# A change to a kernel

A Trainium2 kernel in raw Bass. Each change is traced through the code before it is run; then its result is given, and at the end why.

## The inputs

From the reference program:

~~~python
D_MODEL = 1024
BATCH = 1
SEQ = 512
DEPTH = 1
HEAD_DIM = 64
N_HEADS_NSA = 8
N_KV_NSA = 2
GROUP_NSA = N_HEADS_NSA // N_KV_NSA
N_HEADS_DIL = 8
ROPE_THETA = 500000.0
ROPE_DIM = HEAD_DIM // 4
CMP_BLOCK = 32
CMP_STRIDE = 16
CMP_HIDDEN = 256
SLC_BLOCK = 64
SLC_TOPK = 16
WIN_NSA = 512
DIL_CONFIGS = ((128, 1), (512, 4), (2048, 16))
BAND_BLOCK = 128
SLC_CHUNK = 64
N_EXPERTS = 32
TOP_K = 4
D_FF = D_MODEL
SWIGLU_LIMIT = 7.0
SWIGLU_ALPHA = 1.702
RMS_EPS = 1e-6
NEG_INF = -1e30
FORCE_SCORE = 1e9
Q_NSA = N_HEADS_NSA * HEAD_DIM
KV_NSA = N_KV_NSA * HEAD_DIM
Q_DIL = N_HEADS_DIL * HEAD_DIM
MIX_WIDTH = Q_NSA + Q_DIL
IN_WIDTHS = (Q_NSA, KV_NSA, KV_NSA, KV_NSA, KV_NSA, KV_NSA, KV_NSA, 3 * N_HEADS_NSA, Q_DIL, Q_DIL, Q_DIL)
IN_WIDTH = sum(IN_WIDTHS)
IN_SPLITS = tuple(int(s) for s in np.cumsum(IN_WIDTHS)[:-1])
SCALE = HEAD_DIM ** -0.5
kernel_name = "hybrid_nsa_dilated_moe_layer"
_drawn_inputs = setup_inputs
def setup_inputs(seed: int = 0) -> dict:
    key = jax.random.key(seed)
    ks = jax.random.split(key, 26)
    f32 = jnp.float32
    L = DEPTH
    def nrm(k, shape, scale):
        return jax.random.normal(k, shape, f32) * scale
    def gain(k, shape):
        return 1.0 + 0.05 * jax.random.normal(k, shape, f32)
    start = jax.random.randint(ks[2], (BATCH, 1), 0, 2048, jnp.int32)
    return {
        "x": nrm(ks[0], (BATCH, SEQ, D_MODEL), 1.0),
        "c": nrm(ks[1], (BATCH, D_MODEL), 1.0),
        "positions": start + jnp.arange(SEQ, dtype=jnp.int32)[None, :],
        "w_ada": nrm(ks[3], (L, D_MODEL, 6 * D_MODEL), D_MODEL ** -0.5),
        "b_ada": nrm(ks[4], (L, 6 * D_MODEL), 0.02),
        "g_pre_mix": gain(ks[5], (L, D_MODEL)),
        "g_post_mix": gain(ks[6], (L, D_MODEL)),
        "g_pre_ffn": gain(ks[7], (L, D_MODEL)),
        "g_post_ffn": gain(ks[8], (L, D_MODEL)),
        "w_in": nrm(ks[9], (L, D_MODEL, IN_WIDTH), D_MODEL ** -0.5),
        "cmp_pos": nrm(ks[10], (L, CMP_BLOCK, HEAD_DIM), 0.1),
        "w_cmp_k1": nrm(ks[11], (L, CMP_BLOCK * HEAD_DIM, CMP_HIDDEN), (CMP_BLOCK * HEAD_DIM) ** -0.5),
        "w_cmp_k2": nrm(ks[12], (L, CMP_HIDDEN, HEAD_DIM), CMP_HIDDEN ** -0.5),
        "w_cmp_v1": nrm(ks[13], (L, CMP_BLOCK * HEAD_DIM, CMP_HIDDEN), (CMP_BLOCK * HEAD_DIM) ** -0.5),
        "w_cmp_v2": nrm(ks[14], (L, CMP_HIDDEN, HEAD_DIM), CMP_HIDDEN ** -0.5),
        "g_out_nsa": gain(ks[15], (L, Q_NSA)),
        "g_out_dil": gain(ks[16], (L, Q_DIL)),
        "w_o": nrm(ks[17], (L, MIX_WIDTH, D_MODEL), MIX_WIDTH ** -0.5),
        "w_router": nrm(ks[18], (L, D_MODEL, N_EXPERTS), D_MODEL ** -0.5),
        "b_router": nrm(ks[19], (L, N_EXPERTS), 0.01),
        "w_up": nrm(ks[20], (L, N_EXPERTS, D_MODEL, 2 * D_FF), D_MODEL ** -0.5),
        "b_up": nrm(ks[21], (L, N_EXPERTS, 2 * D_FF), 0.02),
        "w_down": nrm(ks[22], (L, N_EXPERTS, D_FF, D_MODEL), D_FF ** -0.5),
        "b_down": nrm(ks[23], (L, N_EXPERTS, D_MODEL), 0.02),
    }
def setup_inputs(seed=0):
    import zlib
    import numpy as np
    out = dict(_drawn_inputs(seed))
    spreads = {}
    factors = {'b_up': 6.024, 'b_down': 8.0}
    for name, (base, spread) in spreads.items():
        noise = np.random.default_rng([zlib.crc32(name.encode()), seed]).standard_normal(out[name].shape)
        drawn = base * np.exp(spread * noise) if base else spread * noise
        out[name] = __import__('jax').numpy.asarray(drawn.astype(out[name].dtype))
    for name, factor in factors.items():
        out[name] = (out[name] * factor).astype(out[name].dtype)
    return out
~~~

## The kernel

This version passes the check below. Parts that the changes do not touch are left out, as marked.

~~~python
from contextlib import ExitStack
import numpy as np
import concourse.bass as bass
from concourse import mybir
ALU = mybir.AluOpType
ACT = mybir.ActivationFunctionType
AX = mybir.AxisListType
F32 = mybir.dt.float32
BF16 = mybir.dt.bfloat16
I32 = mybir.dt.int32
U32 = mybir.dt.uint32
P = 128
SEQ = 512
D = 1024
NT = SEQ // P
KT = D // P
HD = 64
N_EXP = 32
TOP_K = 4
# ... lines 20 to 23 left out
TILE = 4096
# ... lines 25 to 28 left out
MAX_CH = 104
N_CYC = 10
N_PART = 4 * N_CYC + 2
# ... lines 32 to 43 left out
def shape_constants():
# ... lines 45 to 51 left out
        mult = (dist >= 0) * ((dist <= 128).astype(int) + (dist % 4 == 0) + (dist % 16 == 0))
# ... lines 53 to 68 left out
    t[:, C_I96:C_I96 + MAX_CH + 1] = np.arange(MAX_CH + 1)[None]
# ... lines 70 to 75 left out
def hybrid_layer(nc, a, out):
# ... lines 77 to 84 left out
    xn2_d = nc.dram_tensor("xn2_rows", (4 * SEQ, D // 4), F32).ap()
    x2_d = nc.dram_tensor("x2_rows", (SEQ, D), F32).ap()
    y_d = nc.dram_tensor("slot_rows", (MAX_CH * SLOTS, D), F32).ap()
    bias_d = nc.dram_tensor("bias_parts", (N_EXP, 36, D // 4), BF16).ap()
    gbf_d = nc.dram_tensor("gain_row", (P, D), F32).ap()
    mod_d = nc.dram_tensor("mod_rows", (2, D), F32).ap()
    with ExitStack() as ctx:
        W_ALL = 53200
        arena = ctx.enter_context(nc.sbuf_tensor("arena", [P, W_ALL], F32))
        ps = ctx.enter_context(nc.psum_tensor("ps", [P, 8, 512], F32))
        def sem(name):
            return ctx.enter_context(nc.semaphore(name))
        def take(at, *shape, parts=P, dt=F32):
            n = int(np.prod(shape))
            v = arena[0:parts, at:at + (n if dt in (F32, I32, U32) else n // 2)]
            if dt != F32:
                v = v.bitcast(dt)
            if len(shape) > 1:
                names = "abcd"[:len(shape)]
                v = v.rearrange(f"p ({' '.join(names)}) -> p {' '.join(names)}",
                                **{k: s for k, s in zip(names[1:], shape[1:])})
            return v
# ... lines 107 to 111 left out
        tiles = [[take((6 * par + n) * TILE, *((2, 2 * D) if n < 4 else (4, D))) for n in range(6)]
                 for par in range(2)]
        PRE_AT, KEEP_AT = 10 * TILE, 12 * TILE
        stage = [take(0, NT, 512), take(2048, NT, 512)]
        xn = take(0, NT, D)
# ... lines 117 to 121 left out
        yrows = take(26624, NT, D)
# ... lines 123 to 125 left out
        xs = take(36864, NT, D)
# ... lines 127 to 130 left out
        ygain = [take(24576, 2, D), take(30720, 2, D)]
# ... lines 132 to 136 left out
        bias_f = take(4096, 3 * D // 4)
        bias_b = take(26624, 3, 3 * D // 4, dt=BF16)
        gbf = take(6144, D)
# ... lines 140 to 146 left out
        ident = ck[:, C_ID:C_ID + P]
        bsel = put(3, 4, SLOTS, dt=BF16)
        ab2 = put(16)
        ctab = put(3 * N_PART + 1, parts=1, dt=I32)
        fin = put(20)
        c_act = fin[:, 0:KT]
        biasw = put(4, D // 4, dt=BF16)
        gidx_all, slot_i, gk = put(MAX_CH, dt=I32), put(16, dt=I32), put(NT, TOP_K)
# ... lines 155 to 162 left out
        ybuf = put(D)
# ... lines 164 to 209 left out
        at_pos = [take(R_AT + 982 + 21 * n, N_PART, parts=32, dt=BF16) for n in range(2)]
        before_pos = [take(R_AT + 1024 + 22 * n, N_PART + 2, parts=32, dt=BF16) for n in range(2)]
        n_b = [take(R_AT + 1068 + 64 * n, P, parts=32, dt=BF16) for n in range(2)]
        xgT_words, turned_words = [v.rearrange("p k s -> p (k s)") for v in (xgT, turned)]
        flat_e, over = [xgT_words[:, P * n:P * (n + 1)].rearrange("p (i e) -> p i e", e=32) for n in range(2)]
        off, jump, first_n = [turned_words[:, 32 * n:32 * (n + 1)] for n in range(3)]
        prod = take(R_AT + 1280, 16, 32)
        flatk, chunk_of, slot_of = [take(R_AT + 1792 + 16 * n, 16) for n in range(3)]
        gsum = take(R_AT + 1848, NT)
        in_slot = take(R_AT + 2064, 16, SLOTS, dt=BF16)
        in_chunk, tok_chunk = [take(R_AT + 2320 + 832 * n, 16, MAX_CH, dt=BF16) for n in range(2)]
        picked = take(R_AT + 1856, NT, MAX_CH, parts=32, dt=BF16)
# ... lines 222 to 228 stand in the diff
                (("ada", 8), 1), (("ada", 9), 0), (("ada", 10), 1), (("ada", 11), 0), (("in", 4), 1), (("c1", 0), 2),
                (("in", 5), 0), (("wo", 0), 0), (("wo", 1), 1)]
        ADA_AT = {m: n for n, m in enumerate((0, 2, 1, 3, 4, 5, 6, 7, 8, 9, 10, 11))}
        at_ring = {item: n for n, (item, slot) in enumerate(RING)}
        IN_COLS = [(0, 512), (512, 1024), (1024, 1304), (1304, 1816), (1816, 2328), (2328, 2840)]
        def ring_view(n):
            (kind, m), slot = RING[n]
            v = ring[slot]
            if kind == "c1":
                return v.rearrange("p (m n) -> p m n", n=256)
            w = IN_COLS[m][1] - IN_COLS[m][0] if kind == "in" else 512
# ... lines 240 to 256 left out
        consts_in, x_in, vec_in, c_in, pos_in, bias_in, wr_in, wv_in = [
            sem(n) for n in ("consts_in", "x_in", "vec_in", "c_in", "pos_in", "bias_in", "wr_in",
                               "wv_in")]
        ring_in = [sem("ring_in0"), sem("ring_in1"), sem("ring_in2")]
        ada_ps, gb_sb = [sem(n) for n in ("ada_ps", "gb_sb")]
        row_turn = sem("row_turn")
        mod_copied, mod_out, mod_in = sem("mod_copied"), sem("mod_out"), sem("mod_in")
        bconst, repl_ready, bias_split, bias_out = [sem(n) for n in ("bconst", "repl_ready", "bias_split", "bias_out")]
        vt_ps, vt_sb, row_sb, modc_ps, modc_sb = [sem(n) for n in ("vt_ps", "vt_sb", "row_sb", "modc_ps", "modc_sb")]
        chain = sem("dve_chain")
        silu_e, silu_ready, trig_in, trig_ready = [sem(n) for n in ("silu_e", "silu_ready", "trig_in", "trig_ready")]
        sumsq, ms_ready, root_ready = [sem(n) for n in ("sumsq", "ms_ready", "root_ready")]
        xn_ready, tile_tr, ev_dve, ev_act = [sem(n) for n in ("xn_ready", "tile_tr", "ev_dve", "ev_act")]
        pj_ps, pj_ev, roped, tg_ps, tg_ev, ab_ready = [
            sem(n) for n in ("pj_ps", "pj_ev", "roped", "tg_ps", "tg_ev", "ab_ready")]
        blk_ready, blk_zero, hid_u, gel_in, gel_out, hid_ready, hid_tr, hid_sb, cv_ps, cv_sb = [
            sem(n) for n in ("blk_ready", "blk_zero", "hid_u", "gel_in", "gel_out", "hid_ready", "hid_tr",
                             "hid_sb", "cv_ps", "cv_sb")]
        sc_ps, sc_in, sc_exp, pc_ready, pc_tr, pc_sb = [
            sem(n) for n in ("sc_ps", "sc_in", "sc_exp", "pc_ready", "pc_tr", "pc_sb")]
        qk_done, neg_ready, exp_done, scl_ready, scaled_act, scaled_pool = [
            sem(n) for n in ("qk_done", "neg_ready", "exp_done", "scl_ready", "scaled_act", "scaled_pool")]
        tr_done, pt_dve, pt_act, pv_done, o_ev, o_sq = [
            sem(n) for n in ("tr_done", "pt_dve", "pt_act", "pv_done", "o_ev", "o_sq")]
        sq_added, osum_ps, orstd_ready, y_nsa, y_sum, yg_ready = [
            sem(n) for n in ("sq_added", "osum_ps", "orstd_ready", "y_nsa", "y_sum", "yg_ready")]
        diag_ready, diag_ps, wo_ps, x2_ready, x2_out, xn2_out, logit_ps, mask_ready, count_ps, ctab_ready = [
            sem(n) for n in ("diag_ready", "diag_ps", "wo_ps", "x2_ready", "x2_out", "xn2_out", "logit_ps",
                             "mask_ready", "count_ps", "ctab_ready")]
        gx_in, gx_out = sem("gx_in"), sem("gx_out")
        tile_in = [[sem(f"tile_in{par}{n}") for n in range(6)] for par in range(2)]
        tile_used = [sem(f"tile_used{n}") for n in range(6)]
        gbf_out, x2_back, idx_moved, act_turn, picked_sb, spread_ps = [
            sem(n) for n in ("gbf_out", "x2_back", "idx_moved", "act_turn", "picked_sb", "spread_ps")]
        order_sb, order_ps = [sem(n) for n in ("order_sb", "order_ps")]
        SCALED, ABOVE, AT_RANK, LATER, TABLES = 1, 2, 3, 4, 5
        RANK, POS, OFF, LISTS = 1, 2, 3, 4
        biasw_in = [sem(f"biasw_in{n}") for n in range(4)]
        pick_ready, pick_ps, idx_ready, gathered, xg_turned, xgT_ready = [
            sem(n) for n in ("pick_ready", "pick_ps", "idx_ready", "gathered", "xg_turned", "xgT_ready")]
        glu_ready, sig_ready, act_ready, y_ready, turn = [
            sem(n) for n in ("glu_ready", "sig_ready", "act_ready", "y_ready", "pool_turn")]
        actT_ready = [sem("actT_ready0"), sem("actT_ready1")]
# ... lines 300 to 307 stand in the diff
            return 4 + t if t < NT else t % 2
        GROUPS = [("qraw", j) for j in range(4)] + [("qrot", j) for j in range(4)] + \
                 [("dup", j) for j in range(6)] + [("kwin", j) for j in range(2)] + \
                 [("qdil", j) for j in range(4)] + [("kdil", j) for j in range(4)]
        at_group = {g: n for n, g in enumerate(GROUPS)}
        NORM_X, NORM_O = range(2)
        SQ_X, SQ_ALL = 4, 4 + 3 * NT
        def y_norm(i):
            return 3 + 2 * i, SQ_X + 3 * i + 2
        def h_norm(i):
            return 4 + 2 * i, SQ_X + 3 * i + 3
        NORM_ALL = 2 + 2 * NT
        ORD, NCH, FIRST = 0, N_PART, 2 * N_PART
# ... lines 321 to 328 left out
        def _(sp):
# ... lines 330 to 344 left out
            def load_rows():
                by_place = a["b_ada"][:, 3 * D:5 * D].rearrange("l (z p j) -> p (l z) j", z=2, p=P)
# ... lines 347 to 355 left out
            for n, ((kind, m), slot) in enumerate(RING):
# ... lines 357 to 376 left out
                if (kind, m) == ("in", 5):
                    sp.wait_ge(gb_sb, 2)
# ... lines 379 to 385 left out
            def load_tile(n, par, e):
                part = w_up[n] if n < 4 else w_dn[n - 4]
                src = part[:, bass.ds(e, 1)] if not isinstance(e, int) else part[:, e:e + 1]
                sp.dma_start(take((6 * par + n) * TILE, TILE), src.rearrange("p e n -> p (e n)"))\
# ... lines 390 to 414 left out
            def of_place(table, q, lo, hi):
                return sp.value_load(ctab[0:1, bass.ds(q + table, 1)] if not isinstance(q, int)
                                     else ctab[0:1, q + table:q + table + 1], min_val=lo, max_val=hi)
# ... lines 418 to 432 left out
            def load_expert(q, done, par, slot):
                e = of_place(ORD, q, 0, N_EXP - 1)
                used = of_place(FIRST, done, 1, MAX_CH)
                if par:
                    load_bias(slot, e)
                for n in range(6):
                    sp.wait_ge(tile_used[n], used)
                    if not par and n == 4:
                        load_bias(slot, e)
                    load_tile(n, par, e)
            with sp.Fori(0, N_CYC) as cyc:
                load_expert(cyc * 4 + 2, cyc * 4 + 1, 1, 1)
# ... lines 445 to 451 stand in the diff
                sp.wait_ge(fin_dve, i + 1)
                sp.dma_start(out[i * P:(i + 1) * P, :], yg[i][2]).then_inc(out_done, 16)
            sp.wait_ge(out_done, 16 * NT)
        @block.gpsimd
        def _(pool):
            pool.wait_ge(ring_in[0], 32)
            pool.dma_start(bias_f[:, 0:512], a["b_up"][0].rearrange("e (h n) -> (e h) n", h=4)).then_inc(bias_in, 16)
            pool.dma_start(bias_f[:, 512:768], a["b_down"][0].rearrange("e (h n) -> (e h) n", h=4)).then_inc(bias_in, 16)
            pool.memset(onesb, 1.0).then_inc(bconst, 1)
            pool.memset(ones_f, 1.0).then_inc(bconst, 1)
            pool.memset(biasw, 0.0).then_inc(bconst, 1)
# ... lines 463 to 481 left out
            pool.tensor_copy(identb, ident).then_inc(bconst, 1)
# ... lines 483 to 508 left out
            for i in range(NT):
                pool.tensor_scalar(repl[0:32, i].rearrange("p (g s) -> p g s", g=4), bc(ident[0:32, 0:32], 1, 4),
# ... lines 511 to 520 left out
            total = pool.value_load(ctab[0:1, FIRST + N_PART:FIRST + N_PART + 1], min_val=N_PART, max_val=MAX_CH - 3)
            last = pool.value_load(ctab[0:1, FIRST + N_PART - 1:FIRST + N_PART], min_val=N_PART - 1, max_val=MAX_CH - 4)
            early = [pool.snap(((last + (3 - n)) // 4) * 16 + 16) for n in range(4)]
# ... lines 524 to 532 left out
            def fetch(i, k, done):
                n = TOP_K * i + k
                pool.indirect_dma_start(yg[i][k], None, y_d, bass.IndirectOffsetOnAxis(slot_i[:, n:n + 1], 0))\
# ... lines 536 to 539 left out
            for i in range(NT):
                for k in range(TOP_K - 1):
                    fetch(i, k, fin_in[i])
# ... lines 543 to 548 left out
        def _(act_e):
# ... lines 550 to 555 left out
            def square(src, col, before):
                act_e.activation(junk, src, ACT.Square, accum_out=st[:, 0, col:col + 1]).then_inc(sumsq, 1)
                act_e.wait_ge(sumsq, before + 1)
            act_e.wait_ge(c_in, 16)
            act_e.activation(ctmp[:, 0, :], cvec, ACT.Exp, scale=-1.0).then_inc(silu_e, 1)
            act_e.wait_ge(silu_ready, 1)
            act_e.wait_ge(x_in, 16 * NT)
            for i in range(NT):
                act_e.activation(xn[:, i, :], xs[:, i, :], ACT.Square, accum_out=st[:, 0, i:i + 1])\
                    .then_inc(sumsq, 1)
            root(NORM_X)
            for half in range(2):
                act_e.wait_ge(ab_ready, half + 1)
                for kt in (4 * half + 1, 4 * half + 3):
                    act_e.wait_ge(tile_tr, TILE_H + kt + 1)
                    act_e.activation(hT[:, kt, :], ps[:, TURN_BANK[kt], :], ACT.Identity, bias=ab1[:, 8 + kt:9 + kt],
                                     scale=ab1[:, kt:kt + 1]).then_inc(ev_act, 1)
            def proj_evac(n):
                for i in range(NT):
# ... lines 575 to 581 left out
                    if n == 0 or n == 3 or n == 4:
# ... lines 583 to 586 left out
                        act_e.activation(stage[1 if n == 4 else 0][:, i, :], b, ACT.Copy).then_inc(pj_ev, 1)
                    elif n == 1:
                        if i == 0:
                            act_e.wait_ge(bias_split, 5)
                        for dup in range(2):
                            act_e.activation(kdup[:, i, :, dup, :], b[:, 0:384].rearrange("p (g d) -> p g d", d=HD),
                                             ACT.Copy)
                        act_e.activation(v_slc[:, i, :], b[:, 384:512], ACT.Copy).then_inc(pj_ev, 1)
                    elif n == 2:
                        for dup in range(2):
                            act_e.activation(
                                stage[1][:, i, 0:256].rearrange("p (g u d) -> p g u d", g=2, u=2)[:, :, dup, :],
                                b[:, 0:128].rearrange("p (g d) -> p g d", d=HD), ACT.Copy)
                        act_e.activation(v_win[:, i, :], b[:, 128:256], ACT.Copy)
                        act_e.activation(sg[:, i, :], b[:, 256:280], ACT.Exp, scale=-1.0).then_inc(pj_ev, 1)
                    else:
                        act_e.activation(v_dil[:, i, :], b, ACT.Copy).then_inc(pj_ev, 1)
# ... lines 604 to 609 left out
            def gelu(i):
                if i == 2:
                    act_e.wait_ge(hid_u, 1)
                    act_e.activation(gel_u, ps[:, 3, 0:256], ACT.Copy).then_inc(gel_in, 1)
                    act_e.wait_ge(gel_in, 2)
                    act_e.activation(gel_e, gel_t, ACT.Exp, scale=-2.0 * float(np.sqrt(2.0 / np.pi)))\
# ... lines 616 to 628 left out
            def scale_first(u):
                act_e.wait_ge(scl_ready, u + 1)
                for n, (i, at) in enumerate(units[u][2]):
                    pb = probs[:, u % 4, 0, span(i, at)]
                    ins = act_e.activation(pb, pb, ACT.Copy, scale=scl[:, u % 4, 2 * n:2 * n + 1])
# ... lines 634 to 639 left out
            def mod_part(m):
# ... lines 641 to 644 left out
                act_e.activation(mod_row, ps[0:1, 2, :], ACT.Copy).then_inc(mod_copied, 1)
                act_e.wait_ge(mod_copied, n + 1)
# ... lines 647 to 661 left out
            for u, (ty, pr, rows) in enumerate(units):
                if ty == N_DIL:
# ... lines 664 to 666 left out
                    act_e.activation(pT[:, u % 2, 0, 0:w], ps[:, 4, 0:w], ACT.Copy).then_inc(pt_act, 1)
# ... lines 668 to 678 left out
            for i in range(NT):
                for n in range(2):
# ... lines 681 to 683 left out
                    act_e.activation(half, ps[:, t % 2 * 2, :], ACT.Copy, scale=orstd[:, i:i + 1]).then_inc(y_nsa, 1)
# ... lines 685 to 688 left out
                act_e.activation(xn2[:, i, :], xs[:, i, :], ACT.Square, accum_out=st[:, 5, i:i + 1]).then_inc(sumsq, 1)
                act_e.wait_ge(tile_tr, TILE_2 + 2 * i + 2)
                act_e.activation(hT[:, 4:8, i * P:(i + 1) * P], ps[:, 5, :].rearrange("p (k q) -> p k q", q=P), ACT.Copy)\
# ... lines 692 to 694 left out
            act_e.activation(gk, gk, ACT.Exp).then_inc(gx_out, 1)
            act_e.activation(actT[:, 0, 0, 0:16], ab2, ACT.Sigmoid).then_inc(y_ready, 1)
            act_e.wait_ge(ctab_ready, 1)
            total = act_e.value_load(ctab[0:1, FIRST + N_PART:FIRST + N_PART + 1], min_val=1, max_val=MAX_CH - 3)
            with act_e.Fori(0, (total + 3) // 4) as four:
                for n in range(4):
                    c = four * 4 + n
                    for y in range(2):
                        act_e.wait_ge(glu_ready, c * 2 + y + 1)
                        act_e.activation(sw_s[:, y], sw_g[:, y], ACT.Sigmoid, scale=ALPHA).then_inc(sig_ready, 1)
                    act_e.wait_ge(tile_used[5], c + 1)
                    act_e.wait_ge(written[n], four * 16 + 16)
                    act_e.sem_inc(act_turn, 1)
                    mine = ybuf[SLOTS * n:SLOTS * (n + 1), :]
                    for g in range(4):
                        ins = act_e.activation(mine[:, 256 * g:256 * (g + 1)], ps[32 * g:32 * g + 32, 5, 0:256], ACT.Copy)
                    ins.then_inc(y_ready, 1)
                    act_e.wait_ge(y_ready, c + 2)
                    act_e.sem_inc(act_turn, 1)
                    act_e.dma_start(y_d[bass.ds(c * SLOTS, SLOTS), :], mine).then_inc(written[n], 16)
            act_e.activation(fin[:, 16:17], gk[:, 0, 0:1], ACT.Sqrt)
            def tail_square(i):
                act_e.wait_ge(y_tail, i + 1)
                act_e.activation(yg[i][3].rearrange("p (h n) -> p h n", h=2), y_ps[i], ACT.Square, accum_out=fin[:, i:i + 1]).then_inc(sumsq, 1)
# ... lines 719 to 729 stand in the diff
            def link(ins):
                links[0] += 1
                ins.then_inc(chain, 1)
                v.wait_ge(chain, links[0])
            def rstd(norm, n, width):
                ss, ms, rt_, r, t = [st[:, row, 0:n] for row in range(5)]
                v.wait_ge(sumsq, SQ_X)
                v.tensor_scalar(ms, ss, 1.0 / width, EPS, ALU.mult, ALU.add).then_inc(ms_ready, 1)
                v.wait_ge(root_ready, norm + 1)
                link(v.reciprocal(r, rt_))
                link(v.tensor_tensor(t, r, r, ALU.mult))
# ... lines 741 to 743 left out
            def rstd_of(place, sums, col):
                k, squares = place
                ms, rt_, r, t = [st[:, row, col:col + 1] for row in range(1, 5)]
                v.wait_ge(sumsq, squares)
                if len(sums) == 2:
                    link(v.tensor_tensor(sums[0], sums[0], sums[1], ALU.add))
                v.tensor_scalar(ms, sums[0], 1.0 / D, EPS, ALU.mult, ALU.add).then_inc(ms_ready, 1)
# ... lines 751 to 787 left out
            rstd(NORM_X, 4, D)
# ... lines 789 to 855 left out
            def gain_diag(m, half, n):
                if n:
                    v.wait_ge(diag_ps, n)
                for q in range(4):
                    kt = 4 * half + q
                    col = (16, 40)[m] + kt
                    ins = v.tensor_scalar(diag[:, q, :], ident, modc[:, col:col + 1], None, ALU.mult)
                ins.then_inc(diag_ready, 1)
            def gain_evac(m, half, n):
                v.wait_ge(diag_ps, n + 1)
                v.tensor_copy((gbm, gbf)[m][:, half * 512:(half + 1) * 512], ps[:, GAIN_BANK[n], :]).then_inc(gb_sb, 1)
                v.wait_ge(gb_sb, n + 1)
# ... lines 868 to 1032 left out
            def route(i):
# ... lines 1034 to 1038 left out
                ins = v.tensor_tensor(gk[:, i, :], top8[:, i, 0:TOP_K], top8[:, i, 0:1].broadcast_to([P, TOP_K]),
# ... lines 1040 to 1099 left out
            for n in range(2):
                v.tensor_scalar(at_pos[n], const(C_I96, N_PART)[0:32], at, 2.0 * n, ALU.subtract, ALU.is_equal)
                ins = v.tensor_scalar(before_pos[n][:, 0:N_PART + 1], const(C_I96, N_PART + 1)[0:32], at, 2.0 * n,
# ... lines 1103 to 1108 left out
            v.tensor_copy(ctab, ps[0:1, 4, 0:3 * N_PART + 1]).then_inc(ctab_ready, 1)
# ... lines 1110 to 1120 left out
            chunks = const(C_I96, MAX_CH)
            v.tensor_tensor(in_chunk[:, 4:16], bc(chunks, 1, 12), bc(chunk_of[:, 4:16], 2, MAX_CH), ALU.is_equal)\
                .then_inc(pick_ready, 1)
            link(v.tensor_tensor(in_chunk[:, 0:4], bc(chunks, 1, 4), bc(chunk_of[:, 0:4], 2, MAX_CH), ALU.is_equal))
# ... lines 1125 to 1128 left out
            link(v.tensor_reduce(gsum, gk, AX.X, ALU.add))
            link(v.reciprocal(gsum, gsum))
            v.tensor_tensor(gk, gk, bc(gsum, 2, TOP_K), ALU.mult)
            v.wait_ge(pick_ps, 1)
            v.tensor_copy(picked, ps[0:32, 3, 0:NT * MAX_CH].rearrange("p (i c) -> p i c", c=MAX_CH))\
                .then_inc(picked_sb, 1)
            v.wait_ge(spread_ps, 1)
            v.tensor_scalar(gidx_all, ps[:, 2, 0:MAX_CH], ck[:, C_QUART:C_QUART + 1], None, ALU.add)\
# ... lines 1137 to 1144 left out
            link(v.tensor_tensor(keep, gk, is_last, ALU.mult))
            link(v.tensor_reduce(far_gate, keep, AX.X, ALU.add))
            for row, top in ((slots4, far), (gk, far_gate)):
# ... lines 1148 to 1165 left out
            total = v.value_load(ctab[0:1, FIRST + N_PART:FIRST + N_PART + 1], min_val=1, max_val=MAX_CH - 3)
            BASE = links[0]
            PER = 5
            with v.Fori(0, total) as c:
# ... lines 1170 to 1194 left out
                v.wait_ge(tile_used[3], c + 1)
                shift_rows()
            assert n_in[0] == PER
            for n in range(6):
                v.memset(act[:, 0, n:n + 1], 0.0).then_inc(glu_ready, 1)
            tail = [0]
            def tstep(ins):
                tail[0] += 1
                ins.then_inc(tail_chain, 1)
                v.wait_ge(tail_chain, tail[0])
            def add_row(i, k):
                return v.scalar_tensor_tensor(out=yg[i][0], in0=yg[i][k], scalar=gk[:, i, k:k + 1], in1=yg[i][0],
# ... lines 1207 to 1216 stand in the diff
            v.wait_ge(x2_back, 32)
            def gained(i):
                return v.tensor_tensor(yg[i][1].rearrange("p (h n) -> p h n", h=2), y_ps[i],
                                       gbf_fin.rearrange("p (h n) -> p h n", h=2), ALU.mult)
            def final_rstd(k, lo, hi):
                ms, r, t = [fin[:, at + lo:at + hi] for at in (4, 8, 12)]
                v.wait_ge(root_ready, NORM_ALL + k)
                tstep(v.reciprocal(r, r))
                tstep(v.tensor_tensor(t, r, r, ALU.mult))
                tstep(v.tensor_tensor(t, t, ms, ALU.mult))
                tstep(v.tensor_scalar(t, t, -0.5, 1.5, ALU.mult, ALU.add))
                tstep(v.tensor_tensor(r, r, t, ALU.mult))
            def mean_square(lo, hi):
                v.tensor_scalar(fin[:, 4 + lo:4 + hi], fin[:, lo:hi], 1.0 / D, EPS, ALU.mult, ALU.add).then_inc(ms_ready, 1)
# ... lines 1231 to 1251 stand in the diff
            pe.wait_ge(vec_in, 16 * 8)
            pe.transpose(ps[:, 7, 0:88], vr, ident[0:88, 0:88])
            pe.transpose(ps[:, 7, 128:144], cposr, ident[0:16, 0:16]).then_inc(vt_ps, 1)
            pe.wait_ge(silu_ready, 1)
            def arrived(item):
                n = at_ring[item]
                pe.wait_ge(ring_in[RING[n][1]], 16 * (len(before_in_slot(n)) + 1))
                return ring_view(n)
            def ada(n):
                w = arrived(("ada", n))
                if n:
# ... lines 1263 to 1268 left out
            def ada_t(n):
                row = mrow[:, ADA_AT[n] % 2, :]
                pe.wait_ge(row_sb, ADA_AT[n] + 1)
                total = ck[:, C_SEL4:C_SEL4 + 1] if n < PE_ADA else ones_f[:, 0:1]
                if 6 <= n < 10:
                    if n > 6:
                        pe.wait_ge(mod_copied, n - 6)
                    ins = pe.matmul(ps[0:1, 2, :], total, row, start=True, stop=True)
                else:
                    for q in range(4):
                        ins = pe.matmul(ps[:, 3, 4 * n + q:4 * n + q + 1], row[:, q * P:(q + 1) * P],
                                        total, start=True, stop=True)
                ins.then_inc(modc_ps, 1)
            def turn_tiles(part):
                for kt in part:
                    if kt >= 6:
                        pe.wait_ge((ev_dve, ev_act)[kt % 2], 3)
                    for i in range(NT):
                        if kt == 0:
                            pe.wait_ge(xn_ready, i + 1)
                        ins = pe.transpose(ps[:, TURN_BANK[kt], i * P:(i + 1) * P], xn[:, i, kt * P:(kt + 1) * P], ident)
# ... lines 1290 to 1294 left out
            ada_t(0)
            ada_t(2)
            turn_tiles((4, 5))
            def first_projection():
                w = arrived(("in", 0))
                for i in range(NT):
                    for kt in range(4):
# ... lines 1302 to 1305 left out
                        if i == 3 and kt == 1:
                            ada_t(3)
                    if i == 1:
                        ada(1)
                    if i == 2:
                        ada_t(1)
                        ada(3)
                for kt in (4, 5):
                    pe.wait_ge((ev_dve, ev_act)[kt % 2], 3)
                    for i in range(NT):
                        pe.matmul(ps[:, pj_bank(i), :], hT[:, kt, i * P:(i + 1) * P], w[:, kt, :],
                                  start=False, stop=False)
                    if kt == 4:
                        turn_tiles((6, 7))
                for i in range(NT):
                    for kt in (6, 7):
                        if i == 0:
                            pe.wait_ge((ev_dve, ev_act)[kt % 2], 4)
# ... lines 1324 to 1332 stand in the diff
                for i in range(NT):
                    t = PJ[n] + i
                    if t >= NT + 2:
                        pe.wait_ge(pj_ev, t - 1)
                    for kt in range(KT):
                        ins = pe.matmul(ps[:, pj_bank(t), 0:width], hT[:, kt, i * P:(i + 1) * P], w[:, kt, :],
                                        start=(kt == 0), stop=(kt == KT - 1))
                    ins.then_inc(pj_ps, 1)
                    if i in between:
                        between[i]()
            def turn_group(g):
                kind, j = GROUPS[g]
                if g >= 4:
                    pe.wait_ge(tg_ev, g - 3)
                for i in range(NT):
                    if kind == "dup":
                        src = kdup[:, i, j].rearrange("p u d -> p (u d)")
                    else:
                        buf = stage[{"qraw": 0, "qrot": 0, "kwin": 1, "qdil": 0, "kdil": 1}[kind]]
                        src = buf[:, i, j * P:(j + 1) * P]
                    ins = pe.transpose(ps[:, 4 + g % 4, i * P:(i + 1) * P], src, ident)
                ins.then_inc(tg_ps, 1)
            def turn_groups(lo, hi):
                for g in range(lo, hi):
                    turn_group(g)
            def gain_product(n, bank_free):
                pe.wait_ge(diag_ready, n + 1)
                pe.wait_ge(*bank_free)
                for q in range(4):
# ... lines 1362 to 1368 stand in the diff
                pe.wait_ge(modc_sb, 3)
                for m in range(16):
                    pe.matmul(ps[0:64, 3, 0:256], blk[:, m, 0:2, :], wk[:, m, :], start=(m == 0), stop=(m == 15))
# ... lines 1372 to 1377 stand in the diff
                for j in range(2):
                    ins = pe.transpose(ps[:, 2, j * P:(j + 1) * P], gel_u[:, j * P:(j + 1) * P], ident)
                ins.then_inc(hid_tr, 1)
            def compressed():
                pe.wait_ge(hid_sb, 1)
                pe.wait_ge(wr_in, 112)
                for j in range(2):
                    pe.matmul(ps[:, 3, 0:64], w2k[:, j].rearrange("p u d -> p (u d)"), hidT[:, j, 0:64],
                              start=(j == 0), stop=(j == 1))
                for g in range(2):
                    for j in range(2):
                        ins = pe.matmul(ps[:, 3, 64 + g * HD:64 + (g + 1) * HD],
                                        hidv[:, j, g].rearrange("p r c -> p (r c)"), w2v[:, j, :],
                                        start=(j == 0), stop=(j == 1))
                ins.then_inc(cv_ps, 1)
            first_projection()
            pe.wait_ge(bconst, ONES)
            project(1, {0: lambda: ada_t(4), 2: lambda: ada_t(5), 3: lambda: ada_t(6)})
            pe.wait_ge(pj_ev, PJ[0] + NT)
            turn_groups(0, 4)
            project(2, {3: lambda: ada_t(7)})
            pe.wait_ge(roped, 1)
# ... lines 1400 to 1409 stand in the diff
                pe.wait_ge(cv_sb, 1)
                pe.wait_ge(bconst, BCONST)
                pe.wait_ge(tg_ev, at_group[("qdil", 3)] + 1)
                for i in range(NT):
                    rhs = bc(cm_b[:, 32 * i:32 * (i + 1)], 1, 8)
                    pe.matmul(ps[:, 4 + i // 2, (i % 2) * 256:(i % 2 + 1) * 256], identb, rhs, start=(i % 2 == 0),
                              stop=False, skip_group_check=True)
                for pair in range(4):
                    for i in range(NT):
                        at = (i % 2) * 256 + pair * 64
                        ins = pe.matmul(ps[:, 4 + i // 2, at:at + 64], qraw[:, pair, i * P:(i + 1) * P],
                                        kcT[:, pair // 2].rearrange("p u c -> p (u c)"), start=False, stop=(pair == 3),
# ... lines 1422 to 1442 left out
            def first_scores():
                pe.wait_ge(cv_sb, 1)
                pe.wait_ge(gb_sb, 2)
                qk(0)
                gain_product(3, (gb_sb, 3))
            project(5, {0: compressed_scores, 1: lambda: gain_product(2, (tg_ev, 20)), 2: first_scores})
            pe.wait_ge(roped, 5)
            pe.wait_ge(sc_in, 1)
            pe.wait_ge(gb_sb, 4)
# ... lines 1452 to 1459 left out
            def turn(u):
# ... lines 1461 to 1464 left out
                for h in range(2):
                    for kb in range(width(u) // P):
                        cols = slice(kb * P, (kb + 1) * P)
                        ins = pe.transpose(ps[:, 4 + h, cols], probs[:, u % 4, h, cols], ident)
                ins.then_inc(tr_done, 1)
            def turn_compressed(g):
# ... lines 1471 to 1473 left out
                for i in range(NT):
                    ins = pe.transpose(ps[:, 7, i * P:(i + 1) * P], p_cmp[:, i, g * P:(g + 1) * P], ident)
# ... lines 1476 to 1529 left out
            def turn_x2(i):
# ... lines 1531 to 1536 left out
                for half in range(2):
                    for k in range(4):
                        ins = pe.transpose(ps[:, 4 + half, k * P:(k + 1) * P], xs[:, i, 4 * half + k:D:KT], ident)
# ... lines 1540 to 1595 left out
            pe.matmul(ps[0:1, 4, ORD:ORD + N_PART], expb[0:32, 0:1], at_pos[0], start=True, stop=True)
            for n in range(2):
                pe.matmul(ps[0:1, 4, NCH:NCH + N_PART], n_b[n][:, 0:1], at_pos[n], start=(n == 0), stop=(n == 1))
            for n in range(2):
                ins = pe.matmul(ps[0:1, 4, FIRST:FIRST + N_PART + 1], n_b[n][:, 0:1], before_pos[n][:, 0:N_PART + 1],
# ... lines 1601 to 1604 left out
            for i in range(1, NT):
                for k in range(TOP_K):
                    n = TOP_K * i + k
                    pe.matmul(ps[0:32, 3, MAX_CH * i:MAX_CH * (i + 1)], in_slot[:, n, :], in_chunk[:, n, :],
                              start=(k == 0), stop=(k == TOP_K - 1))
            pe.wait_ge(pick_ready, 2)
            for n in range(16):
                ins = pe.matmul(ps[0:32, 3, 0:MAX_CH], in_slot[:, n, :], tok_chunk[:, n, :], start=(n == 0), stop=(n == 15))
# ... lines 1613 to 1616 left out
            for i in range(NT):
                ins = pe.matmul(ps[:, 2, 0:MAX_CH], repl[0:32, i, :], picked[:, i, :], start=(i == 0),
                                stop=(i == NT - 1))
            ins.then_inc(spread_ps, 1)
            for _ in range(40):
                pe.matmul(ps[:, 0, 0:P], ident, ident, start=True, stop=True)
            pe.wait_ge(idx_ready, 1)
            pe.wait_ge(ctab_ready, 1)
            def part(q, par, slot, loads, bias_loads):
                def of_part(table, lo, hi):
                    at = ctab[0:1, q + table:q + table + 1] if isinstance(q, int) else ctab[0:1, bass.ds(q + table, 1)]
                    return pe.value_load(at, min_val=lo, max_val=hi)
                chunks = of_part(NCH, 1, 16)
                first = of_part(FIRST, 0, MAX_CH)
                with pe.Fori(0, chunks) as j:
# ... lines 1632 to 1635 left out
                    for y, n in UP_ORDER:
                        if y == 0:
                            pe.wait_ge(tile_in[par][n], loads)
                        for k in range(2):
                            for g in range(4):
                                at = y * D + 256 * g
# ... lines 1642 to 1644 left out
                        if y:
                            ins.then_inc(tile_used[n], 1)
# ... lines 1647 to 1655 left out
                    for y in range(2):
# ... lines 1657 to 1660 left out
                                ins = pe.matmul(out_of(5, g), actT[:, y, k, :],
                                                tiles[par][4 + y][:, k, 256 * g:256 * (g + 1)],
                                                start=False, stop=(y == 1 and k == 3))
                        ins.then_inc(tile_used[4 + y], 1)
            part(0, 1, 2, 16, 16)
            part(1, 0, 0, 16, 16)
            pe_only = bass.OrderedEngineSet([pe.engine])
            with nc.Fori(0, N_CYC, engines=pe_only, hint_back_edge=True) as cyc:
                part(cyc * 4 + 2, 1, 1, cyc * 32 + 32, cyc * 16 + 16)
                part(cyc * 4 + 3, 0, 0, cyc * 16 + 16, cyc * 16 + 16)
                part(cyc * 4 + 4, 1, 3, cyc * 32 + 48, cyc * 16 + 16)
                part(cyc * 4 + 5, 0, 0, cyc * 16 + 32, cyc * 16 + 32)
# ... lines 1673 to 1682 stand in the diff
                for h in range(2):
# ... lines 1684 to 1697 stand in the diff
def kernel(**inputs):
    import concourse.bacc as _bacc
    from concourse.bass_utils import run_bass_kernel_spmd as _run
    nc = _bacc.Bacc("TRN2", target_bir_lowering=False, num_devices=1)
    arrays, args = {}, {}
    for name in _INS:
        arr = np.ascontiguousarray(inputs[name])
        arrays[f"in_{name}"] = arr
        args[name] = nc.dram_tensor(f"in_{name}", arr.shape, mybir.dt.from_np(arr.dtype), kind="ExternalInput").ap()
    out = nc.dram_tensor("out_y", (SEQ, D), F32, kind="ExternalOutput").ap()
    hybrid_layer(nc, args, out)
    r = _run(nc, [arrays], core_ids=[0])
    return np.asarray(r.results[0]["out_y"]).reshape(1, SEQ, D)
~~~

## The check

Each version is built for the chip and then run in the instruction-level simulator with its race detector on. The run must end, and the outputs must be finite and agree with the reference within bounds. A version can fail by a data race, a semaphore race, a deadlock, NaN or inf, wrong values, a read of memory that it has not written, or a refusal by the build. The simulator fills memory that was never written with NaN and refuses most reads of bytes that still belong to an earlier tile.

## Change 1, to the kernel above

~~~diff
--- before.py
+++ after.py
@@ -222,7 +222,7 @@
         xn2 = yrows
         yg = [[take(6 * TILE + (TOP_K * i + k) * D, D) for k in range(TOP_K)] for i in range(NT)]
         x2fin = take(10 * TILE, NT, D)
-        gbf_fin, diag3 = take(11 * TILE, D), take(11 * TILE + D, NT, P)
+        gbf_fin, diag3, diag2 = take(11 * TILE, D), take(11 * TILE + D, NT, P), take(11 * TILE + D + NT * P, P)
         y_ps = [ps[:, 2 * i:2 * i + 2, :] for i in range(NT)]
         RING = [(("ada", 0), 0), (("ada", 2), 2), (("in", 0), 1), (("ada", 1), 0), (("ada", 3), 2), (("ada", 4), 0),
                 (("in", 1), 2), (("ada", 5), 0), (("ada", 6), 1), (("in", 2), 0), (("ada", 7), 1), (("in", 3), 2),
@@ -300,8 +300,8 @@
         written = [sem(f"written{n}") for n in range(4)]
         up_ps = [sem("up_ps0"), sem("up_ps1")]
         fin_in, fin_last = [[sem(f"{n}{i}") for i in range(NT)] for n in ("fin_in", "fin_last")]
-        y_tail, out_done, tail_chain, scaled_y = [
-            sem(n) for n in ("y_tail", "out_done", "tail_chain", "scaled_y")]
+        y_tail, out_done, tail_chain, scaled_y, first_term = [
+            sem(n) for n in ("y_tail", "out_done", "tail_chain", "scaled_y", "first_term")]
         fin_dve = sem("fin_dve")
         PJ = {n: NT * n for n in range(6)}
         def pj_bank(t):
@@ -445,7 +445,9 @@
                 load_expert(cyc * 4 + 4, cyc * 4 + 3, 1, 3)
                 load_expert(cyc * 4 + 5, cyc * 4 + 4, 0, 0)
             sp.wait_ge(gbf_out, 16)
-            sp.wait_ge(fin_in[NT - 1], 48)
+            last = sp.value_load(ctab[0:1, FIRST + N_PART - 1:FIRST + N_PART], min_val=N_PART - 1, max_val=MAX_CH - 4)
+            sp.wait_ge(tile_used[4], last)
+            sp.wait_ge(tile_used[5], last)
             sp.dma_start(gbf_fin, gbf_d).then_inc(x2_back, 16)
             sp.dma_start(x2fin, x2_d.rearrange("(i p) n -> p i n", p=P)).then_inc(x2_back, 16)
             for i in range(NT):
@@ -719,11 +721,13 @@
             def tail_root(k, lo, hi):
                 act_e.wait_ge(ms_ready, NORM_ALL + k)
                 act_e.activation(fin[:, 8 + lo:8 + hi], fin[:, 4 + lo:4 + hi], ACT.Sqrt).then_inc(root_ready, 1)
-            for i in range(NT - 1):
+            for i in (2, 3):
+                act_e.wait_ge(fin_in[i], 48)
+                act_e.activation(yg[i][0], yg[i][0], ACT.Copy, scale=gk[:, i, 0:1]).then_inc(first_term, 1)
+            for i in range(NT):
                 tail_square(i)
-            tail_root(1, 0, NT - 1)
-            tail_square(NT - 1)
-            tail_root(2, NT - 1, NT)
+                if i % 2:
+                    tail_root(1 + i // 2, i - 1, i + 1)
         @block.vector
         def _(v):
             links = [0]
@@ -1207,10 +1211,17 @@
                                               op0=ALU.mult, op1=ALU.add)
             for i in range(NT):
                 v.wait_ge(fin_in[i], 48)
-                tstep(v.tensor_scalar(yg[i][0], yg[i][0], gk[:, i, 0:1], None, ALU.mult))
-                tstep(add_row(i, 1))
-                add_row(i, 2).then_inc(scaled_y, 1)
+                if i < 2:
+                    tstep(v.tensor_scalar(yg[i][0], yg[i][0], gk[:, i, 0:1], None, ALU.mult))
+                else:
+                    v.wait_ge(first_term, i - 1)
+                if i < NT - 1:
+                    tstep(add_row(i, 1))
+                    add_row(i, 2).then_inc(scaled_y, 1)
+                else:
+                    add_row(i, 1).then_inc(scaled_y, 1)
                 if i == 1:
+                    v.tensor_scalar(diag2, ident, gk[:, NT - 1, 2:3], None, ALU.mult)
                     for n in range(NT):
                         ins = v.tensor_scalar(diag3[:, n, :], ident, gk[:, n, 3:4], None, ALU.mult)
                     ins.then_inc(scaled_y, 1)
@@ -1231,21 +1242,20 @@
             def result(i):
                 v.scalar_tensor_tensor(out=yg[i][2], in0=yg[i][1], scalar=fin[:, 8 + i:9 + i], in1=x2fin[:, i, :],
                                        op0=ALU.mult, op1=ALU.add).then_inc(fin_dve, 1)
-            last = NT - 1
-            for i in range(last):
+            for i in range(NT):
                 v.wait_ge(sumsq, SQ_ALL + 1 + i)
-                if i == last - 1:
-                    mean_square(0, last)
+                if i % 2:
+                    mean_square(i - 1, i + 1)
                 ins = gained(i)
-            tstep(ins)
-            final_rstd(1, 0, last)
-            for i in range(last):
-                result(i)
-            v.wait_ge(sumsq, SQ_ALL + NT)
-            mean_square(last, NT)
-            tstep(gained(last))
-            final_rstd(2, last, NT)
-            result(last)
+                if i:
+                    tstep(ins)
+                if i == 1:
+                    final_rstd(1, 0, 2)
+                    result(0)
+            result(1)
+            final_rstd(2, 2, 4)
+            result(2)
+            result(3)
         @block.tensor
         def _(pe):
             pe.wait_ge(consts_in, 16)
@@ -1324,9 +1334,6 @@
                         ins = pe.matmul(ps[:, pj_bank(i), :], hT[:, kt, i * P:(i + 1) * P], w[:, kt, :],
                                         start=False, stop=(kt == KT - 1))
                     ins.then_inc(pj_ps, 1)
-            def last_rows():
-                ada_t(10)
-                ada_t(11)
             def project(n, between):
                 w = arrived(("in", n))
                 width = IN_COLS[n][1] - IN_COLS[n][0]
@@ -1362,7 +1369,7 @@
                     ins = pe.matmul(ps[:, GAIN_BANK[n], q * P:(q + 1) * P], ones_f, diag[:, q, :], start=True, stop=True)
                 ins.then_inc(diag_ps, 1)
             def hidden():
-                gain_product(1, (gb_sb, 1))
+                gain_product(0, (mod_copied, 4))
                 wk = arrived(("c1", 0))
                 pe.wait_ge(wv_in, 32)
                 pe.wait_ge(blk_ready, 1)
@@ -1372,6 +1379,7 @@
                     ins = pe.matmul(ps[64:128, 3, 0:256], blk[:, m, 2:4, :], wv_half[m // 8][:, m % 8, :],
                                     start=(m == 0), stop=(m == 15))
                 ins.then_inc(hid_u, 1)
+                gain_product(1, (gb_sb, 1))
             def hidden_turned():
                 pe.wait_ge(hid_ready, 1)
                 pe.wait_ge(gb_sb, 2)
@@ -1400,10 +1408,10 @@
             turn_groups(4, 8)
             pe.wait_ge(roped, 2)
             turn_groups(8, 14)
-            project(3, {1: lambda: ada_t(8), 2: lambda: ada_t(9), 3: last_rows})
+            project(3, {1: lambda: ada_t(8), 2: lambda: ada_t(9), 3: lambda: ada_t(10)})
             pe.wait_ge(roped, 3)
             turn_groups(14, 16)
-            project(4, {0: lambda: gain_product(0, (mod_copied, 4)), 1: hidden, 2: hidden_turned, 3: compressed})
+            project(4, {0: lambda: ada_t(11), 1: hidden, 2: hidden_turned, 3: compressed})
             pe.wait_ge(roped, 4)
             turn_groups(16, 20)
             def compressed_scores():
@@ -1673,10 +1681,15 @@
             for n in range(3):
                 pe.matmul(ps[0:SLOTS, 7, 0:SLOTS], bsel[:, 0, 0, :], bsel[:, 0, 1, :], start=True, stop=True)\
                     .then_inc(tile_used[5], 1)
-            def three_terms(i):
+            def first_terms(i):
                 pe.wait_ge(scaled_y, i + 1 + (i > 1))
                 for h in range(2):
-                    pe.matmul(y_ps[i][:, h, :], ident, yg[i][0][:, 512 * h:512 * (h + 1)], start=True, stop=False)
+                    pe.matmul(y_ps[i][:, h, :], ident, yg[i][0][:, 512 * h:512 * (h + 1)], start=(i < NT - 1), stop=False)
+            def third_term(i):
+                pe.wait_ge(scaled_y, 3)
+                pe.wait_ge(fin_in[i], 48)
+                for h in range(2):
+                    pe.matmul(y_ps[i][:, h, :], diag2, yg[i][2][:, 512 * h:512 * (h + 1)], start=True, stop=False)
             def last_term(i):
                 pe.wait_ge(scaled_y, 3)
                 pe.wait_ge(fin_last[i], 16)
@@ -1684,14 +1697,13 @@
                     ins = pe.matmul(y_ps[i][:, h, :], diag3[:, i, :], yg[i][3][:, 512 * h:512 * (h + 1)],
                                     start=False, stop=True)
                 ins.then_inc(y_tail, 1)
-            three_terms(0)
-            three_terms(1)
-            last_term(0)
-            three_terms(2)
-            last_term(1)
-            three_terms(3)
-            last_term(2)
-            last_term(3)
+            first_terms(0)
+            first_terms(1)
+            third_term(NT - 1)
+            first_terms(2)
+            first_terms(3)
+            for i in range(NT):
+                last_term(i)
 _INS = ["x", "c", "positions", "w_ada", "b_ada", "g_pre_mix", "g_post_mix", "g_pre_ffn", "g_post_ffn", "w_in",
         "cmp_pos", "w_cmp_k1", "w_cmp_k2", "w_cmp_v1", "w_cmp_v2", "g_out_nsa", "g_out_dil", "w_o", "w_router",
         "b_router", "w_up", "b_up", "w_down", "b_down"]
~~~

### Trace

1. Hunks in order.
 - `diag2` is added at 11*TILE+D+512, 128 words.
 - Semaphore `first_term` is added.
 - SP's wait on `fin_in[NT - 1]` is replaced by `tile_used[4]` and `tile_used[5]` against a loaded `last`.
 - ScalarE scales `yg[2][0]` and `yg[3][0]`, then runs squares in pairs with roots.
 - VectorE skips those scalings, skips `add_row(3, 2)`, and writes `diag2`.
 - VectorE's final normalisation is regrouped as (0,1) and (2,3).
 - `last_rows` is removed; `ada_t(11)` moves to `project(4)` i=0.
 - `gain_product(0)` moves into `hidden`, and `gain_product(1)` moves behind the hidden matmuls.
 - TensorE's tail gets `first_terms`, `third_term` and a final loop of `last_term`.

2. Space for `diag2`. 11*TILE = 45056. `gbf_fin` covers 45056 to 46079, `diag3` 46080 to 46591, `diag2` 46592 to 46719. The tile ends at 49152, so nothing overlaps. These bytes are par 1, tile 5, last read in part 40. VectorE writes `diag2` after `fin_in[1] >= 48`. Pool's `early[n]` values count exactly the chunks below `last` in each residue, plus one initial 16. Each written chunk lies behind ScalarE's `tile_used[5] >= c + 1`. The lines where pool waits on `early` are left out, but `diag3` has the same lifetime in the same tile.

3. SP's early reload. Can `x2fin` (tile 4, par 1) or `gbf_fin` (tile 5, par 1) be overwritten while still in use? Parts 0, 2, ..., 40 use par 1, and part 41 uses par 0. `last` = FIRST[41] is the number of chunks in parts 0 to 40. `tile_used[4]` and `[5]` rise once per chunk, on the final matmul with that tile. Reaching `last` means part 40 is finished. TensorE also waited on `tile_in[1][4]` before reading, so the load itself has landed. The three extra increments of `tile_used[5]` come later from the same engine. The load has the bounds pool uses, and SP already reads `ctab` in `of_place`. As for `x2_d`, its source `xs` sits at 36864 = 9*TILE, which is par 1 tile 3, so the store had to finish reading it before that tile was loaded; the exact wait for the rows in `x2_d` is left out.

4. ScalarE's scalings. It waits `fin_in[2] >= 48`, writes `yg[2][0]` in place, and raises `first_term` to 1; then i=3 raises it to 2. VectorE waits `i - 1`, giving 1 and 2. A per-partition scale on a Copy is already used with `orstd`. `gk` is final before VectorE enters its chunk loop, whose `glu_ready` increments ScalarE has consumed. Pool's first three gathers of each row do not need `tail_square`, so delaying the squares closes no cycle on the printed lines.

5. `scaled_y` by hand: i=0 gives 1; i=1 gives 2; the last `diag3` write gives 3; i=2 gives 4; i=3 gives 5 through `add_row(3, 1)`. `first_terms` waits 1, 2, 4, 5, and `third_term` waits 3. `diag2` is issued before `diag3` on the same VectorE queue, which is strict FIFO, so 3 covers it. Row 3 totals g0*r0 + g1*r1 by VectorE, g2*r2 by `diag2`, g3*r3 by `diag3`: all four terms, once each.

6. PSUM flags for row 3. `y_ps[3]` is banks 6 and 7. `third_term(3)` opens both with `start=True`, `first_terms(3)` has `start=False`, and `last_term(3)` closes. The matmuls in between open banks 4 and 5, and the Trainium skill's PSUM page limits a first matmul's clearing to its own bank.

7. Does removing `last_term(0)` from in front of `first_terms(2)` expose bank 5? Formerly `fin_last[0]` stood there, covering ScalarE's reads `ps[32 * g:32 * g + 32, 5, 0:256]` for part 41. Now `first_terms(2)` waits `scaled_y >= 4`, VectorE's i=2 waits `first_term >= 1`, and ScalarE issues that only after its whole chunk loop, each chunk of which waits `y_ready`. The new scaling itself orders bank 5. Banks 6 and 7 are written after `scaled_y >= 3`, when VectorE's chunk loop is finished; ScalarE's printed loop reads only bank 5.

8. Final phase. ScalarE: squares 0 and 1, root 1, squares 2 and 3, root 2. VectorE at i=0 waits SQ_ALL+1 and runs `gained(0)`. At i=1 it waits SQ_ALL+2, then `mean_square(0, 2)`, `gained(1)`, a chain step, `final_rstd(1, 0, 2)`, `result(0)`. i=2 has its chain step. i=3 computes `mean_square(2, 4)` and steps. Then come `result(1)`, root 2, `result(2)`, `result(3)`. `fin_dve` rises in row order, as SP expects. `result(1)` reads fin column 9 while ScalarE writes columns 10 and 11: disjoint. `result(3)` overwrites `yg[3][2]`, which `third_term` reads, but `y_tail` 4 and `sumsq` stand between. `tail_square` writes `yg[i][3]` only after `last_term(i)`.

9. The move of `ada_t(11)`. It waits `row_sb >= 12` and writes bank 3 columns 44 to 47. `hidden`, with its `modc_sb >= 3` wait, comes after, at i=1. The danger is VectorE waiting for the twelfth `modc_ps` before the third `roped`, since TensorE now needs `roped >= 3` before `ada_t(11)`. VectorE's lines there are left out, so this stays open.

10. The gain products. Could `gain_product(1)` collide with ScalarE's copy of bank 3 after `hid_u`? Its `bank_free` is (gb_sb, 1), the evacuation of gain 0, whose bank was freed by `mod_copied` (bank 2). `hidden_turned` waits `gb_sb >= 2` before using bank 2. In the old order `hidden`'s matmuls into bank 3 followed gain 1 with no `gb_sb >= 2` wait between, so bank 3 is excluded. Gain 1 uses bank 2, and no collision follows.

11. A cycle through gain 1? It now stands behind `wv_in >= 32`, `blk_ready` and `modc_sb >= 3`. SP waits `gb_sb >= 2` right after issuing the load of ("in", 5). If the wv load followed that wait, or VectorE made `blk_ready` or `modc_sb` 3 after evacuating gain 1, there would be a hang. ("c1", 0) precedes ("in", 5) in `RING`, so that item is safe. The wv issue and VectorE's order are left out. `project(5)` comes later, so its own load is not involved. Nothing printed closes the cycle.

12. Weighing. Counts, banks, flags and bytes agree in the tail. The riskiest new access is TensorE's `first_terms(2)` into bank 5, closed by `v.wait_ge(first_term, i - 1)`. The remaining doubt is a deadlock in the reordered `ada_t` and gain products, which the printed lines do not show. The forecast is a pass.

Verdict before the run: it passes the check (chance of passing: 73 in 100).

### Result

The version passed the check. It also gave the right result on a Trainium2 chip.

## Why change 1 passed

A near version failed with a data race:

~~~text
PsumBankConflict: PSUM bank conflict (core 0): Activation READ(ps) and the earlier DVE READ(ps) both use PSUM bank 0, partitions 0-31, and nothing orders them: the earlier instruction is DVE instruction #1679 and engine Activation is only synchronized with DVE instructions through #1678.
Prior Instruction I-2738 : DVE TensorTensor wait:S[y_tail]>=1 out=[dt.float32@arena_set+25600:[[53200, 128], [1, 1024]]] in=[dt.float32@ps_set:[[4096, 128], [1, 1024]], dt.float32@arena_set+45056:[[53200, 128], [1, 1024]]] op=AluOpType.mult 
[cut]
~~~

From that version to this one:

~~~diff
--- before.py
+++ after.py
@@ -1244,16 +1244,13 @@
                                        op0=ALU.mult, op1=ALU.add).then_inc(fin_dve, 1)
             for i in range(NT):
-                if i == 2:
-                    v.wait_ge(sumsq, SQ_ALL + 2)
-                    mean_square(0, 2)
-                if i == 3:
+                v.wait_ge(sumsq, SQ_ALL + 1 + i)
+                if i % 2:
+                    mean_square(i - 1, i + 1)
+                ins = gained(i)
+                if i:
+                    tstep(ins)
+                if i == 1:
                     final_rstd(1, 0, 2)
                     result(0)
-                    v.wait_ge(sumsq, SQ_ALL + 4)
-                    mean_square(2, 4)
-                v.wait_ge(y_tail, i + 1)
-                ins = gained(i)
-                if i > 1:
-                    tstep(ins)
             result(1)
             final_rstd(2, 2, 4)
~~~

The easiest break is two engines reading one finished row in PSUM. `tail_square(i)` has ScalarE read `y_ps[i]`, and `gained(i)` has VectorE read the same two banks. Both become possible once `y_tail` reaches i + 1. The line that keeps them apart is `v.wait_ge(sumsq, SQ_ALL + 1 + i)`. SQ_ALL is 4 + 3*4 = 16, so row 0 waits for 17, which only ScalarE's square of row 0 supplies, on completion. While ScalarE squares the next row, VectorE reads other banks, since each row owns `2 * i:2 * i + 2`.

The near version issued `gained(0)` and `gained(1)` behind `v.wait_ge(y_tail, i + 1)` alone. Its sumsq wait before `gained(2)` covered only the squares of rows 0 and 1, and only `gained(3)` stood behind its own row's square. Its message names `gained(0)`: DVE TensorTensor I-2738, `wait:S[y_tail]>=1`, reading 1024 words from the start of `ps`, the gain at 45056 (`gbf_fin`), and writing 25600, which is `yg[0][1]`. The cut message does not print the Activation READ, but in ScalarE's printed tail only `tail_square(0)` reads bank 0.

The rule is in the message and in the Trainium skill's PSUM page: two engines on one bank and quadrant collide, reads against reads included. The page reports error 1004 and wrong read data on trn2; no chip run of the near version is shown.

The trace in hindsight. The forecast was right. One phrase is loose: step 5 gives g0*r0 of row 3 to VectorE, while ScalarE computes that product, as step 4 says, and VectorE only adds g1*r1 to it. The total is unaffected. Step 8 carried the deciding wait ("VectorE at i=0 waits SQ_ALL+1") but used it only for ordering the arithmetic and the overwrite of `yg[3][2]`. It never asked whether the two readers of `y_ps[i]` share banks. Step 12 named bank 5 under `first_terms(2)` as the riskiest access and missed that pair.

Recounted and holding: `diag2` at 46592 to 46719, `scaled_y` 1, 2, 3, 4, 5, and `last` covering parts 0 to 40.

Steps 9 and 11 left a deadlock open on left-out lines; the simulator pass and the chip run show that none occurs. Step 10 inferred bank 2 for gain 1 by exclusion, since `GAIN_BANK` is not printed. Step 3 left the `x2_d` wait unseen.

To carry over. When a change reorders a tail in which ScalarE and VectorE both read the same PSUM result, check that one engine's read waits on the other's completion and not only on the matmul that produced the data.
